# A change to a kernel

A Trainium2 kernel in Tile. Each change is traced through the code before it is run; then its result is given, and at the end why.

## The inputs

From the reference program:

~~~python
D_MODEL = 2048
BATCH = 1
SEQ = 256
DEPTH = 2
N_MEM = 256
N_MIXERS = 2
N_DIFF_LAYERS = (DEPTH + 1) // 2
N_MLA_LAYERS = DEPTH // 2
ROPE_THETA = 500000.0
Q_BLOCK = 128
EPS = 1e-6
DA_HEAD_DIM = 128
DA_HEADS = D_MODEL // (2 * DA_HEAD_DIM)
DA_ROT = DA_HEAD_DIM // 4
MLA_NOPE = 128
MLA_ROPE = 64
MLA_V = 128
MLA_HEADS = D_MODEL // MLA_V
MLA_Q_LORA = D_MODEL // 4
MLA_KV_LORA = D_MODEL // 4
CA_HEADS = 4
CA_HEAD_DIM = 128
D_FF = 4 * D_MODEL
kernel_name = "hybrid_diffattn_mla_memxattn_sqrelu"
_drawn_inputs = setup_inputs
def setup_inputs(seed: int = 0) -> dict:
    key = jax.random.key(seed)
    ks = jax.random.split(key, 22)
    D = D_MODEL
    return {
        "x": _normal(ks[0], (BATCH, SEQ, D), 1.0),
        "mem": _normal(ks[1], (BATCH, N_MEM, D), 1.0),
        "positions": jnp.broadcast_to(jnp.arange(SEQ, dtype=jnp.int32), (BATCH, SEQ)),
        "attn_norm": _gain(ks[2], (DEPTH, D)),
        "cross_norm": _gain(ks[3], (DEPTH, D)),
        "mlp_norm": _gain(ks[4], (DEPTH, D)),
        "mem_norm": _gain(ks[5], (D,)),
        "final_norm": _gain(ks[6], (D,)),
        "da_wqkv": _normal(ks[7], (N_DIFF_LAYERS, D, 3 * D), D ** -0.5),
        "da_lambda": _normal(ks[8], (N_DIFF_LAYERS, 4, DA_HEAD_DIM), 0.1),
        "da_subln": _gain(ks[9], (N_DIFF_LAYERS, 2 * DA_HEAD_DIM)),
        "da_wo": _normal(ks[10], (N_DIFF_LAYERS, D, D), D ** -0.5),
        "mla_wdown": _normal(ks[11], (N_MLA_LAYERS, D, MLA_Q_LORA + MLA_KV_LORA + MLA_ROPE), D ** -0.5),
        "mla_q_norm": _gain(ks[12], (N_MLA_LAYERS, MLA_Q_LORA)),
        "mla_kv_norm": _gain(ks[13], (N_MLA_LAYERS, MLA_KV_LORA)),
        "mla_wuq": _normal(ks[14], (N_MLA_LAYERS, MLA_Q_LORA, MLA_HEADS * (MLA_NOPE + MLA_ROPE)), MLA_Q_LORA ** -0.5),
        "mla_wukv": _normal(ks[15], (N_MLA_LAYERS, MLA_KV_LORA, MLA_HEADS * (MLA_NOPE + MLA_V)), MLA_KV_LORA ** -0.5),
        "mla_wo": _normal(ks[16], (N_MLA_LAYERS, MLA_HEADS * MLA_V, D), (MLA_HEADS * MLA_V) ** -0.5),
        "ca_wq": _normal(ks[17], (DEPTH, D, CA_HEADS * CA_HEAD_DIM), D ** -0.5),
        "ca_wkv": _normal(ks[18], (DEPTH, D, 2 * CA_HEADS * CA_HEAD_DIM), D ** -0.5),
        "ca_wo": _normal(ks[19], (DEPTH, CA_HEADS * CA_HEAD_DIM, D), (CA_HEADS * CA_HEAD_DIM) ** -0.5),
        "mlp_wup": _normal(ks[20], (DEPTH, D, D_FF), D ** -0.5),
        "mlp_wdown": _normal(ks[21], (DEPTH, D_FF, D), D_FF ** -0.5),
    }
def setup_inputs(seed=0):
    import zlib
    import numpy as np
    out = dict(_drawn_inputs(seed))
    spreads = {}
    factors = {'cross_norm': 8.0,
     'mlp_norm': 2.703,
     'mem_norm': 8.0,
     'final_norm': 2.789,
     'da_subln': 3.83,
     'mla_q_norm': 8.0,
     'mla_kv_norm': 8.0}
    for name, (base, spread) in spreads.items():
        noise = np.random.default_rng([zlib.crc32(name.encode()), seed]).standard_normal(out[name].shape)
        drawn = base * np.exp(spread * noise) if base else spread * noise
        out[name] = __import__('jax').numpy.asarray(drawn.astype(out[name].dtype))
    for name, factor in factors.items():
        out[name] = (out[name] * factor).astype(out[name].dtype)
    return out
~~~

## The kernel

This version passes the check below. Parts that the changes do not touch are left out, as marked.

~~~python
import math
from contextlib import ExitStack
import numpy as np
import concourse.bass as bass
import concourse.tile as tile
from concourse import mybir
from concourse._compat import with_exitstack
F32 = mybir.dt.float32
F32R = mybir.dt.float32r
I32 = mybir.dt.int32
AF = mybir.ActivationFunctionType
ALU = mybir.AluOpType
AX = mybir.AxisListType
P = 128
D = 2048
S = 256
NT = 2
# ... lines 18 to 27 stand in the diff
SC_DA = 1.0 / math.sqrt(128)
SC_MLA = 1.0 / math.sqrt(192)
SC_CA = 1.0 / math.sqrt(128)
DA_ROT, MLA_ROPE = 32, 64
NF = DA_ROT // 2 + MLA_ROPE // 2
G_ATTN, G_CROSS, G_MLP, G_MEM, G_Q, G_KV, G_SUB, NG = 0, 32, 64, 96, 112, 116, 120, 122
C_ID, C_MASK, C_FREQ, NC_ = 0, 128, 256, 256 + NF
@with_exitstack
def trunk(ctx, tc, x, xT, mem, memT, positions, gcols, gfinal, lam_vecs, consts, W, out):
    nc = tc.nc
    def pool(name, bufs, space=None):
        kw = {"space": space} if space else {}
        return ctx.enter_context(tc.tile_pool(name=name, bufs=bufs, **kw))
    keep = pool("keep", 1)
    wraw = pool("wraw", RAWS)
    whalf = pool("whalf", 4)
    units = pool("units", 12)
    work = pool("work", 2)
    small = pool("small", 3)
    banks = pool("banks", 8, bass.MemoryType.PSUM)
    serial = [0]
    def nm(s):
        serial[0] += 1
        return f"{s}_{serial[0]}"
    def unit():
        return units.tile([P, 2, 4, S], F32R, tag="unit", name=nm("unit"))
    def bank(tag="ax"):
        return banks.tile([P, CH], F32, tag="bank", name=nm(tag))
    clock = [0.0]
    side = []
    free_banks = [4]
    class Task:
        def __init__(self, gen):
            self.gen = gen
            self.done = False
            self.waits = None
            self.ready = clock[0]
            self.serial = serial[0]
            side.append(self)
            self.step()
        def step(self):
            try:
                d = next(self.gen)
            except StopIteration:
                self.done = True
                side.remove(self)
                return
            if isinstance(d, Task):
# ... lines 76 to 81 left out
                if not self.waits.done:
                    return math.inf
                self.waits = None
                self.ready = clock[0]
            return self.ready
    def pump():
        while True:
            now = [t for t in side if t.due() <= clock[0]]
            if not now:
                return
            min(now, key=lambda t: (t.ready, t.serial)).step()
    def need(tasks):
        for task in tasks:
            while not task.done:
                nxt = min(side, key=lambda t: (t.due(), t.serial))
                clock[0] = max(clock[0], nxt.due())
                nxt.step()
    class Held:
        def __init__(self, tile):
            self.tile = tile
            self.tasks = []
        def run(self, gen):
            self.tasks.append(Task(gen))
            return self
        def get(self, half, kk, t):
            return self.tile[:, half, kk, t * P : (t + 1) * P]
        def __getitem__(self, i):
            return self.tile[i]
    def side_bank():
        while not free_banks[0]:
            yield 0.5
        free_banks[0] -= 1
        return bank()
    def give_back():
        free_banks[0] += 1
    def mmul(o, stationary, moving, start, stop, alone=True):
        n = 1
        for d in moving.shape[1:]:
            n *= d
        clock[0] += max(0.11, n / 2400 + 0.0133)
        return nc.tensor.matmul(o, stationary, moving, start=start, stop=stop, skip_group_check=not alone)
    def flip(o, src):
        clock[0] += 0.109
        nc.tensor.transpose(o, src, ident)
    def f32(ap):
        return ap.bitcast(F32)
    def load(dst, src, queue=None):
        tc.keep_in_program_order((queue or nc.sync).dma_start(dst, src))
# ... lines 130 to 135 stand in the diff
        raw = raw_tile()
        n = 4 * width
        m = n // loads
        for i in range(loads):
            load(raw[:, i * m : (i + 1) * m], src[:, i * m : (i + 1) * m], queue)
        return halves_of(raw, n, pieces)
    class split_pieces:
# ... lines 143 to 148 stand in the diff
            if at == 0:
# ... lines 150 to 156 stand in the diff
        split = split_pieces(raw, n, pieces)
        for _ in range(pieces):
            split.next()
        return split.halves
    plan = []
    ready = []
    begun = []
    AHEAD = 4
    def fill():
        while len(ready) < AHEAD and plan:
            job = plan.pop(0)
            if callable(job) and job not in begun:
                job.begin()
            if plan and callable(plan[0]):
                begun.append(plan[0])
                plan[0].begin()
            if callable(job):
                ready.append(job())
            else:
                name, i, width = job
                ready.append(split_weights(W[name][i, :, : 4 * width], width))
    taken = [0]
    hooks = {}
    def take():
        fill()
        got = ready.pop(0)
        fill()
        taken[0] += 1
        if taken[0] in hooks:
            for hook in hooks[taken[0]]:
                hook()
        return got
    def unit_part(o, a, h, hi, lo, t, first, last):
        width = o.shape[-1]
        for k in range(2):
            kk = 2 * h + k
            ah, al = a.get(0, kk, t), a.get(1, kk, t)
            wh = hi[:, k * width : (k + 1) * width]
            wl = lo[:, k * width : (k + 1) * width]
            mmul(o, ah, wh, first and kk == 0, False)
            mmul(o, ah, wl, False, False)
            mmul(o, al, wh, False, last and kk == 3)
        pump()
    def matmul_chunk(acts, width=CH, turns=False):
        ps = [bank("mm") for _ in range(NT)]
        n = len(acts)
        def part(u, h, hi, lo, t):
            unit_part(ps[t][:, :width], acts[u], h, hi, lo, t, u == 0, u == n - 1)
        def ready_unit(u):
            need(acts[u].tasks)
        for u in range(n - 2 if turns else n):
            for h, (hi, lo) in enumerate(take()):
                ready_unit(u)
                for t in range(NT):
                    part(u, h, hi, lo, t)
        if turns:
# ... lines 213 to 215 left out
            for t in range(NT):
                for p in parts:
                    part(*p, t)
        return ps
    def chunk_T(acts, dst):
        ps = [bank("mm") for _ in range(2)]
# ... lines 222 to 234 left out
                        mmul(o, hi[:, at], al, False, False, False)
                        mmul(o, lo[:, at], ah, False, last, False)
                pump()
        def task():
            for p in range(2):
                pair_T(dst, p, ps[p])
            yield T_TURN
        dst.run(task())
    def pair_T(dst, p, ps):
        hi = dst[:, 0, 2 * p : 2 * p + 2, :]
        src = ps.rearrange("p (h q) -> p h q", h=2)
        nc.scalar.copy(hi, src)
        nc.vector.tensor_tensor(dst[:, 1, 2 * p : 2 * p + 2, :], src, f32(hi), ALU.subtract)
    def mm3(o, sh, sl, mh, ml, start, stop):
        mmul(o, sh, mh, start, False)
        mmul(o, sh, ml, False, False)
        mmul(o, sl, mh, False, stop)
    const = work.tile([P, NC_], F32, tag="ev", name="const", padded_shape=[P, CH], bufs=EVS)
    g = keep.tile([P, NG], F32, name="g")
    pos = keep.tile([P, NT], I32, name="pos")
    lamv = work.tile([P, 4, P], F32, tag="ev", name="lamv", bufs=EVS)
    xs = [keep.tile([P, D], F32, name=f"x{t}") for t in range(NT)]
    identr = keep.tile([P, P], F32R, name="identr")
    ident = f32(identr)
    maskr = keep.tile([P, P], F32R, name="maskr")
    mhalf = keep.tile([P, 1], F32, name="mhalf")
    nc.vector.memset(mhalf, -0.5)
    def split(dst, t, src):
        n = src.shape[1]
        hi = dst[:, 0, :n, t * P : (t + 1) * P]
        nc.scalar.copy(hi, src)
        nc.vector.tensor_tensor(dst[:, 1, :n, t * P : (t + 1) * P], src, f32(hi), ALU.subtract)
    def scaled(src, cols):
        tmp = work.tile([P, 4, P], F32, tag="ev", name=nm("xg"), bufs=EVS)
        nc.vector.tensor_tensor(tmp, src, cols.unsqueeze(2).broadcast_to([P, 4, P]), ALU.mult)
        return tmp
    def transpose4(src, pt):
        for k in range(4):
            flip(pt[:, k * P : (k + 1) * P], src[:, k * P : (k + 1) * P])
        return pt.rearrange("p (k t) -> p k t", k=4)
    def given_unit(src, u, gcol, pieces=None):
        dst = Held(unit())
        rows = raw_tile().rearrange("p (k t) -> p k t", t=S)
        for k, n in ((0, 1), (1, 1), (2, 2)) if pieces else ((0, 2), (2, 2)):
            load(rows[:, k : k + n], src[:, 4 * u + k : 4 * u + k + n, :])
            if pieces and k == 0:
                load(g, gcols)
            for i in range(k, k + n):
# ... lines 283 to 293 stand in the diff
        nc.vector.tensor_scalar(r[:, :n], ss, 1.0 / count, EPS, ALU.mult, ALU.add)
        nc.gpsimd.tensor_tensor(r[:, :n], r[:, :n], mhalf.broadcast_to([P, n]), ALU.pow)
        return r
    def row_norm(ss, count):
        tot = small.tile([P, 1], F32, tag="tot", name=nm("tot"))
        nc.vector.tensor_reduce(tot, ss, AX.X, ALU.add)
        return rsqrt_mean(tot, 1, count)
    def times(r, c, keep_name):
        o = small.tile([P, 1], F32, tag="times", name=nm(keep_name))
        nc.vector.tensor_scalar(o, r, c, None, ALU.mult)
        return o
    class Stream:
        def __init__(self, gcol):
            self.gcol = gcol
            self.units = {}
            self.ss = [small.tile([P, 4], F32, tag="ss", name=nm("ss"), bufs=6) for _ in range(NT)]
        def feed(self, c, t, ps):
            if c not in self.units:
                self.units[c] = Held(unit())
            xc = xs[t][:, c * CH : (c + 1) * CH]
            def task():
                sum_squares(self.ss[t][:, c : c + 1], xc)
                yield T_ADD
                pt = transpose4(xc, ps)
                split(self.units[c], t, scaled(pt, g[:, self.gcol + 4 * c : self.gcol + 4 * c + 4]))
                yield T_TURN
            self.units[c].run(task())
        def done(self):
            self.rstd = [row_norm(self.ss[t], D)[:, 0:1] for t in range(NT)]
            return [self.units[c] for c in range(4)]
    class Forms(Stream):
        def __init__(self, gcol):
            super().__init__(gcol)
            self.raw = [raw_tile().rearrange("p (k t) -> p k t", t=P) for _ in range(NT)]
            self.forms = {}
        def form(self, key):
            if key not in self.forms:
                self.forms[key] = Held(unit().rearrange("p a k (h t) -> p a (k h) t", t=P))
            return self.forms[key]
        def pieces(self, key):
            f = self.form(key)
            return f.tasks, lambda half, kk: f[:, half, kk]
        def halves(self, key, x, src):
            f = self.form(key)
            hi = f[:, 0, 4 * x : 4 * x + 4]
            nc.scalar.copy(hi, src)
            nc.vector.tensor_tensor(f[:, 1, 4 * x : 4 * x + 4], src, f32(hi), ALU.subtract)
        def feed(self, c, t, ps):
            xc = xs[t][:, c * CH : (c + 1) * CH]
            def task():
# ... lines 344 to 346 left out
                rows = self.raw[t][:, 4 * c : 4 * c + 4]
                cols = g[:, self.gcol + 4 * c : self.gcol + 4 * c + 4]
                nc.vector.tensor_tensor(rows, pt, cols.unsqueeze(2).broadcast_to([P, 4, P]), ALU.mult)
# ... lines 350 to 352 left out
        def sums(self):
# ... lines 354 to 356 left out
            for x in range(2):
                views = [self.raw[t][:, 8 * h + 4 * x : 8 * h + 4 * x + 4] for t in range(NT) for h in range(2)]
# ... lines 359 to 361 left out
        def sums_of(self, x, a11, a12, a21, a22):
            for key, o, p, q, op in (
                ("s1", a22, a21, a22, ALU.subtract), ("s3", a21, a11, a21, ALU.subtract),
                ("s2", a22, a22, a11, ALU.subtract), ("s4", a12, a12, a22, ALU.add),
# ... lines 366 to 369 left out
        def done(self):
            self.rstd = [row_norm(self.ss[t], D)[:, 0:1] for t in range(NT)]
            keys = ("s1", "s2", "s3", "s4")
            task = Task(self.sums())
            for key in keys:
                self.form(key).tasks.append(task)
            return self
        def unit_of(self, u):
            return FormUnit(self, u)
    class GivenForms(Forms):
        def __init__(self, units):
            self.units = units
            self.forms = {}
            task = Task(self.sums())
            for key in ("s1", "s2", "s3", "s4"):
                self.form(key).tasks.append(task)
        def sums(self):
            for x in range(2):
                rows = f32(unit()).rearrange("p a k t -> p (a k) t")
                for h in range(2):
                    part = self.units[2 * h + x].tile
                    in_turn(nc.vector.tensor_tensor(rows[:, 4 * h : 4 * h + 4], f32(part[:, 0]), f32(part[:, 1]), ALU.add))
                    yield T_TURN
                views = [rows[:, 4 * h : 4 * h + 4, t * P : (t + 1) * P] for t in range(NT) for h in range(2)]
                for _ in self.sums_of(x, *views):
                    yield T_TURN
        def pieces(self, key):
            if key in self.forms:
                return super().pieces(key)
            t, h = key
            return [], lambda half, kk: self.units[2 * h + kk // 4].get(half, kk % 4, t)
    class FormUnit:
        def __init__(self, forms, u):
            self.tiles = [forms.form((t, u // 2)) for t in range(NT)]
            self.at = 4 * (u % 2)
            self.tasks = [k for f in self.tiles for k in f.tasks]
        def get(self, half, kk, t):
            return self.tiles[t][:, half, self.at + kk]
    def add_residual(t, c, ps):
        xc = xs[t][:, c * CH : (c + 1) * CH]
        nc.vector.tensor_tensor(xc, xc, ps, ALU.add)
    def evacuate(ps, scale):
        e = work.tile([P, CH], F32, tag="ev", name=nm("ev"), bufs=EVS)
        nc.scalar.activation(e[:, : ps.shape[1]], ps, AF.Copy, scale=scale)
        return e
    def rope(view, cos, sin, heads, half):
        a, b = view[:, :, 0:half], view[:, :, half : 2 * half]
# ... lines 417 to 430 stand in the diff
                yield 0.5
            e = evacuate(ps, scale() if given else scale)
            if rot:
                cos, sin, heads, half = rot
                rope(e.rearrange("p (h d) -> p h d", h=heads), cos, sin, heads, half)
            yield T_ROT + given_wait if rot else T_EV
            b = ps
            if spare:
                b = yield from side_bank()
            split(dst, t, transpose4(e, b))
            if spare:
                give_back()
            yield T_TURN
        dst.run(task())
    def values(ps, t, scale, dst):
        hi = dst[:, 0, 2 * t : 2 * t + 2, :].rearrange("p a b -> p (a b)")
        lo = dst[:, 1, 2 * t : 2 * t + 2, :].rearrange("p a b -> p (a b)")
        if scale is None:
            nc.scalar.copy(hi, ps)
            nc.vector.tensor_tensor(lo, ps, f32(hi), ALU.subtract)
            return
        nc.scalar.activation(hi, ps, AF.Copy, scale=scale)
        nc.vector.scalar_tensor_tensor(lo, ps, scale, f32(hi), ALU.mult, ALU.subtract)
    def val(v, half, kb, lo, n):
        return v[:, half, 2 * kb : 2 * kb + 2, :].rearrange("p a b -> p (a b)")[:, lo : lo + n]
    def softmax(sb, n, scale=None):
        w = CH // n
        nmax = small.tile([P, 4], F32, tag="nmax", name=nm("nmax"))
        ssum = small.tile([P, 4], F32, tag="ssum", name=nm("ssum"))
        pr = work.tile([P, CH], F32, tag="ev", name=nm("p"), bufs=EVS)
        nc.vector.tensor_reduce(nmax[:, :n], sb.rearrange("p (n k) -> p n k", n=n), AX.X, ALU.max, negate=True)
        if scale is not None:
            nc.vector.tensor_scalar(nmax[:, :n], nmax[:, :n], scale, None, ALU.mult)
        for i in range(n):
            nc.scalar.activation(
                pr[:, i * w : (i + 1) * w], sb[:, i * w : (i + 1) * w], AF.Exp,
                bias=nmax[:, i : i + 1], scale=1.0 if scale is None else scale, accum_out=ssum[:, i : i + 1],
            )
        rs = small.tile([P, 4], F32, tag="rsum", name=nm("rsum"))
        nc.vector.reciprocal(rs[:, :n], ssum[:, :n])
        return pr, rs
    def prob_T(src, n, pt):
        for i in range(n):
            flip(pt[:, i * P : (i + 1) * P], src[:, i * P : (i + 1) * P])
        o = raw_tile().bitcast(F32R)[:, : 2 * CH].rearrange("p (a c) -> p a c", a=2)
        nc.scalar.copy(o[:, 0, : n * P], pt[:, : n * P])
        nc.vector.tensor_tensor(o[:, 1, : n * P], pt[:, : n * P], f32(o[:, 0, : n * P]), ALU.subtract)
# ... lines 478 to 492 left out
    def attend4(score_pairs, inputs, v, dst, causal, row_scale=None):
        pTs = [raw_tile().bitcast(F32R).rearrange("p (a b c d) -> p a b c d", a=2, b=2, c=2) for _ in range(2)]
        def probs(t, heads, nk):
            sb = yield from side_bank()
            scores(sb, [score_pairs(h, nk) for h in heads], nk, t, False)
            if causal:
                view = sb[:, : len(heads) * nk].rearrange("p (m k) -> p m k", m=len(heads))[:, :, t * P :]
                nc.vector.tensor_tensor(view, view, f32(maskr).unsqueeze(1).broadcast_to([P, len(heads), P]), ALU.add)
            pr, rs = softmax(sb, len(heads), row_scale and row_scale[t])
            nc.vector.tensor_tensor(
                pr.rearrange("p (h k) -> p h k", k=nk), pr.rearrange("p (h k) -> p h k", k=nk),
                rs[:, : len(heads)].unsqueeze(2).broadcast_to([P, len(heads), nk]), ALU.mult,
# ... lines 505 to 508 left out
            for p in range(heads[0] // 2, heads[-1] // 2 + 1):
                at = (2 * p - heads[0]) * nb
                src = pt[:, at : at + 2 * nb].rearrange("p (h b) q -> p h b q", b=nb)
                hi = pTs[p][:, 0, :, :nb, t * P : (t + 1) * P]
                nc.scalar.copy(hi, src)
                nc.vector.tensor_tensor(pTs[p][:, 1, :, :nb, t * P : (t + 1) * P], src, f32(hi), ALU.subtract)
# ... lines 515 to 565 left out
    def attend_diff(q, k, v, dst, coef, subcols, slack):
        def block(t, heads, out):
            nk = (t + 1) * P
            sb = yield from side_bank()
            comps = [s for h in heads for s in (2 * h, 2 * h + 1)]
            scores(sb, [[(q, s, k[:, 0, s, :nk], k[:, 1, s, :nk])] for s in comps], nk, t, True)
            n = 2 * len(heads)
            pr, rs = softmax(sb, n)
            nc.vector.tensor_tensor(rs[:, :n], rs[:, :n], coef[:, :n], ALU.mult)
            a = work.tile([P, S], F32, tag="a", name=nm("a"))
            for i in range(len(heads)):
# ... lines 577 to 579 left out
                nc.vector.tensor_scalar(ai, p1, rs[:, 2 * i + 1 : 2 * i + 2], None, ALU.mult)
                nc.vector.scalar_tensor_tensor(ai, p0, rs[:, 2 * i : 2 * i + 1], ai, ALU.mult, ALU.add)
# ... lines 582 to 591 left out
            for i, h in enumerate(heads):
# ... lines 593 to 598 left out
        def normed(t, blocks, out):
# ... lines 600 to 602 left out
            ss = small.tile([P, 2], F32, tag="ss2", name=nm("ss2"))
# ... lines 604 to 606 left out
            os = work.tile([P, CH], F32, tag="ev", name=nm("os"), bufs=EVS)
            for h in range(2):
                nc.scalar.activation(os[:, h * S : (h + 1) * S], po[:, h * S : (h + 1) * S], AF.Copy, scale=r[:, h : h + 1])
            yield T_NORM + slack
            pt = transpose4(os, po)
            for i in range(4):
                hi = dst[:, 0, i, t * P : (t + 1) * P]
                nc.scalar.activation(hi, pt[:, i], AF.Copy, scale=subcols[:, i : i + 1])
                nc.vector.scalar_tensor_tensor(dst[:, 1, i, t * P : (t + 1) * P], pt[:, i], subcols[:, i : i + 1], f32(hi), ALU.mult, ALU.subtract)
# ... lines 616 to 640 left out
        plan.extend(j for line in mlp_lines[l] for item in line for j in item.jobs)
# ... lines 642 to 654 left out
    class Seven:
# ... lines 656 to 659 left out
        def __init__(self, name, chunk, b=None):
            self.name, self.chunk, self.b = name, chunk, b
            self.raw = {}
# ... lines 663 to 665 left out
        def fetch(self, i, j, x):
            raw = raw_tile()
            load(raw, self.source(i, j, x))
            return raw
        def begin(self, p, x):
            r, other = self.raw, None
# ... lines 672 to 678 left out
            if other is not None:
                in_turn(nc.vector.tensor_tensor(r[p, x], r[p, x], other, ALU.add))
        def added(self, o, block, x):
            tc.keep_in_program_order(nc.gpsimd.dma_start(o, self.source(*block, x), accum_op=ALU.add))
        def spent(self, p, x):
            if p in self.ADDED:
                after, block = self.ADDED[p]
                self.raw[after, x] = self.raw[p, x]
                self.added(self.raw[p, x], block, x)
        def job(self, p, x):
            def run():
                split = split_pieces(self.raw[p, x], 4 * CH, 2)
# ... lines 691 to 698 left out
        def products(self, a, u, copied, out):
            p, x = u
            tasks, form = a.pieces(self.A[p])
# ... lines 702 to 716 left out
            def add(o, p, q, op=ALU.add):
                nc.vector.tensor_tensor(o, p, q, op)
            def row(tag):
                return work.tile([P, CH], F32, tag="ev", name=nm(tag), bufs=EVS)
            c, b = copied, self.banks
            if p in ("p1", "p5"):
                c[p] = row(p)
                nc.scalar.copy(c[p], o)
            elif p == "p2":
                out(0, 0, o, row("r"))
            elif p == "p6":
                u2, c22 = c["p1"], c["p5"]
                u3, c12 = row("u3"), row("c12")
                add(u2, b["p6"], u2)
                add(c12, b["p3"], u2, ALU.subtract)
                out(0, 1, c12, c12)
                add(u3, b["p7"], u2)
                add(c22, c22, u3, ALU.subtract)
                out(1, 1, c22, c22)
                c["u3"] = u3
            elif p == "p4":
                u3 = c["u3"]
                add(u3, b["p4"], u3)
                out(1, 0, u3, u3)
    class Chained(Seven):
        def begin(self, p, x):
            r = self.raw
            if p in self.B:
                r[p, x] = self.fetch(*self.B[p], x)
            elif p == "p5":
                r[p, x], r["p7", x] = r["p1", x], self.fetch(0, 1, x)
                in_turn(nc.vector.tensor_tensor(r[p, x], r[p, x], r["p7", x], ALU.add))
        def spent(self, p, x):
            if p == "p5":
                self.added(self.raw["p7", x], (1, 1), x)
# ... lines 752 to 773 left out
        line, rest = first[:6], first[6:] + rest
        pairs = []
        held = None
# ... lines 777 to 788 left out
            if p == "p3" and extra > 0 and n > 6:
                line.append(rest.pop(0))
                extra -= 1
            line += [x1, rest.pop(0)]
        line += rest[:2] + held + rest[2:]
        return line, down(MLP_BLOCKS - 1)
    mlp_lines = {l: mlp_line(l) for l in range(2)}
    def diff_line(gi):
        values_of = lambda g: [("da_wqkv", 12 * g + 8 + u, CH) for u in range(4)]
        others = values_of(0) if gi == 0 else [("da_wo", 4 * c + gi - 1, CH) for c in range(4)]
        others = [Item(None, None, [job]) for job in others + values_of(gi + 1)]
        seven = Chained("da_wqkv", 3 * (gi + 1)).items()
        line, others = (others[:1], others[1:]) if gi else (others[:2], others[2:])
        for n in (1, 1, 1, 0, 1, 2, 1) if gi else (1, 1, 0, 0, 1, 2, 1):
            line += seven[:2] + others[:n]
            del seven[:2], others[:n]
        return line
    diff_lines = [diff_line(gi) for gi in range(3)]
    plan_k("da_wqkv", 8)
    for line in diff_lines:
        plan.extend(j for item in line for j in item.jobs)
    plan_rows("da_wo", 2)
    plan_k("ca_wkv0", 4)
    plan_rows("da_wo", 3)
    plan_cross(0)
    plan_mlp(0)
    plan_k("mla_wdown", 8, 3 * P)
    plan_k("mla_wdown_end", 4, 320)
    def plan_q(gi):
        plan.append(("mla_uq_rope", gi, 256))
        plan.append(("mla_uq", gi, CH))
    plan_q(0)
    for gi in range(4):
        if gi > 1:
            plan_rows("mla_wo", gi - 2)
        if gi == 0:
            plan_q(1)
        plan_k("mla_ukv", 2, start=2 * gi)
        if 0 < gi < 3:
            plan_q(gi + 1)
    plan_rows("mla_wo", 2)
    plan_k("ca_wkv1", 4)
    plan_rows("mla_wo", 3)
    plan_cross(1)
    plan_mlp(1)
    first = raw_tile()
    for i in range(4):
        load(first[:, i * CH : (i + 1) * CH], W["da_wqkv"][0][:, i * CH : (i + 1) * CH], nc.scalar)
# ... lines 837 to 843 stand in the diff
        nc.tensor.matmul(idle, blank[:, :P], blank, start=True, stop=True)
# ... lines 845 to 850 stand in the diff
        if 0 < u < 3:
            ready.append(split_weights(W["da_wqkv"][u], CH, loads=2))
            plan.pop(0)
    posf = keep.tile([P, NT], F32, name="posf")
    cos = keep.tile([P, NT, NF], F32, name="cos")
    sin = keep.tile([P, NT, NF], F32, name="sin")
    ang, turn = (
        work.tile([P, 4, 32], F32, tag=f"rope{i}", name=n, bufs=1)
        .rearrange("p a b -> p (a b)")[:, : NT * NF].rearrange("p (t f) -> p t f", t=NT)
        for i, n in enumerate(("ang", "turn"))
    )
    lp = work.tile([P, 2, P], F32, tag="a", name="lp")
    ls = keep.tile([P, 2], F32, name="ls")
    coef = keep.tile([P, 4], F32, name="coef")
    gsub = keep.tile([P, 4], F32, name="gsub")
    gq = keep.tile([P, 4], F32, name="gq")
    def x_pieces(at, n):
        for t, c in [(t, c) for t in range(NT) for c in range(4)][at : at + n]:
            xc = xs[t][:, c * CH : (c + 1) * CH]
            load(xc, x[t * P : (t + 1) * P, c * CH : (c + 1) * CH])
            sum_squares(norm.ss[t][:, c : c + 1], xc)
    def first_norm():
        x_pieces(6, 2)
        load(lamv, lam_vecs)
        norm.rstd = [row_norm(norm.ss[t], D)[:, 0:1] for t in range(NT)]
        da_scales.append(keep2(norm.rstd, SC_DA, "rq"))
        da_scales.append(keep2(norm.rstd, 1.0, "r1"))
        lambdas()
    def tables():
        nc.vector.tensor_copy(posf, pos)
        for t in range(NT):
            nc.vector.tensor_scalar(ang[:, t], const[:, C_FREQ : C_FREQ + NF], posf[:, t : t + 1], None, ALU.mult)
        MAGIC = 1.5 * 2.0**23
        PI_LE = 3.1415925
        nc.vector.tensor_scalar(turn, ang, 1.0 / (2.0 * math.pi), MAGIC, ALU.mult, ALU.add)
        nc.vector.tensor_scalar(turn, turn, MAGIC, None, ALU.subtract)
        for part in (6.28125, 0.0019350051879882812, 2.0 * math.pi - 6.28125 - 0.0019350051879882812):
            nc.vector.scalar_tensor_tensor(ang, turn, -part, ang, ALU.mult, ALU.add)
        nc.vector.tensor_scalar(ang, ang, PI_LE, -PI_LE, ALU.min, ALU.max)
        nc.scalar.activation(sin, ang, AF.Sin)
        nc.vector.tensor_scalar(turn, ang, math.pi / 2.0, -2.0 * math.pi, ALU.is_gt, ALU.mult)
        nc.vector.scalar_tensor_tensor(ang, ang, math.pi / 2.0, turn, ALU.add, ALU.add)
        nc.vector.tensor_scalar(ang, ang, PI_LE, -PI_LE, ALU.min, ALU.max)
        nc.scalar.activation(cos, ang, AF.Sin)
        nc.scalar.copy(identr, const[:, C_ID : C_ID + P])
        nc.scalar.copy(maskr, const[:, C_MASK : C_MASK + P])
    def lambdas():
        lv = lamv.rearrange("p (a b) d -> p a b d", b=2)
        nc.vector.tensor_tensor(lp, lv[:, :, 0, :], lv[:, :, 1, :], ALU.mult)
        nc.vector.tensor_reduce(ls, lp, AX.X, ALU.add)
        nc.scalar.activation(ls, ls, AF.Exp)
        nc.vector.memset(coef, 1.0)
        nc.vector.tensor_tensor(coef[:, 1:2], ls[:, 1:2], ls[:, 0:1], ALU.subtract)
        nc.vector.tensor_scalar(coef[:, 1:2], coef[:, 1:2], -LAMBDA_INIT, None, ALU.add)
        nc.vector.tensor_copy(coef[:, 3:4], coef[:, 1:2])
        for i in range(2):
            nc.vector.tensor_scalar(gq[:, 2 * i : 2 * i + 2], g[:, G_Q + 2 * i : G_Q + 2 * i + 2], SC_MLA, None, ALU.mult)
            nc.vector.tensor_scalar(gsub[:, 2 * i : 2 * i + 2], g[:, G_SUB : G_SUB + 2], 1.0 - LAMBDA_INIT, None, ALU.mult)
    mem_rstd = []
    def mem_norm():
        for t in range(NT):
            ss = small.tile([P, 4], F32, tag="ss", name=nm("ss"), bufs=6)
            rows = raw_tile()
# ... lines 914 to 917 left out
            k = keep.tile([P, 1], F32, name=nm("memr"))
            nc.vector.tensor_copy(k, r[:, 0:1])
            mem_rstd.append(k)
    def keep2(rs, scale, tag):
        o = []
        for t in range(NT):
            k = small.tile([P, 1], F32, tag=tag, name=nm(tag), bufs=4)
            nc.vector.tensor_scalar(k, rs[t], scale, None, ALU.mult)
            o.append(k)
        return o
    def mem_keys(m):
        mk = Held(unit())
        ps = matmul_chunk(m)
        for t in range(NT):
            heads_T(ps[t], t, mem_rstd[t], mk)
# ... lines 933 to 935 left out
        ps = matmul_chunk(m, turns=True)
# ... lines 937 to 960 left out
        held = ahead.pop(0) + project_kv(0)
# ... lines 962 to 988 left out
    def mlp(l, norm, gnext):
# ... lines 990 to 993 left out
        def out(b, c, t, src, r, wait):
# ... lines 995 to 997 left out
            def task():
                nc.scalar.activation(r, src, AF.Relu, scale=rstd[t])
# ... lines 1000 to 1006 left out
        def finish_chunk(of, ps, nxt):
            for t in range(NT):
                if of.kind == "up":
                    r = work.tile([P, CH], F32, tag="ev", name=nm("ev"), bufs=EVS)
# ... lines 1011 to 1019 left out
        def run(line, nxt=None):
# ... lines 1021 to 1045 left out
        line, end = mlp_lines[l]
# ... lines 1047 to 1057 left out
    da_scales = []
# ... lines 1059 to 1065 left out
    hooks[1] = (tables_in,)
    hooks[2] = (lambda: x_pieces(2, 2), tables, forms_of_x,)
    hooks[3] = (lambda: x_pieces(4, 2),)
    hooks[4] = (first_norm,)
    hd = DA_ROT // 2
    def rotation(t):
        return cos[:, t, :hd], sin[:, t, :hd], 4, hd
    def chunk_steps(units_in, finish):
        n = len(units_in)
        ps = [bank("mm") for _ in range(NT)]
        for u, act in enumerate(units_in):
            need(act.tasks)
            for h, (hi, lo) in enumerate(take()):
                for t in range(NT):
                    unit_part(ps[t], act, h, hi, lo, t, u == 0, u == n - 1)
            if u == n - 1:
                finish(ps)
            yield
    def value_steps(dst):
        def finish(ps):
            v = unit()
            for t in range(NT):
                values(ps[t], t, da_scales[1][t], v)
            dst.append(v)
        yield from chunk_steps(acts, finish)
    def output_steps(o):
        for c in range(4):
            def finish(ps):
                for t in range(NT):
                    add_residual(t, c, ps[t])
            yield from chunk_steps([o], finish)
    def rotated_T(src, r, t, i, dst, free):
        nc.scalar.activation(r, src, AF.Copy, scale=da_scales[i][t])
        rope(r.rearrange("p (h d) -> p h d", h=4), *rotation(t))
        def task():
            yield T_ROT + 4.0
            while not free():
                yield 0.5
            b = yield from side_bank()
            split(dst, t, transpose4(r, b))
            give_back()
            yield T_TURN
        dst.run(task())
    def attend_group(q, k, v, slack):
        o = Held(unit())
        attend_diff(q, k, lambda: v[0] if v else None, o, coef, gsub, slack)
        return o
    q, k = Held(unit()), Held(unit())
# ... lines 1114 to 1120 stand in the diff
        o = attend_group(q, k, v, 5.0)
        nq, nk, nv = Held(unit()), Held(unit()), []
        other = value_steps(v) if gi == 0 else output_steps(before)
        other_then = value_steps(nv)
        def produced(t, c, src, r, o=o, pair=(nq, nk)):
            rotated_T(src, r, t, c, pair[c], lambda: all(task.done for task in o.tasks))
        for item in line:
            if item.of is not None:
                item.of.products(made[0], item.u, copied, produced)
            elif next(other, 0) == 0:
                next(other_then)
        next(other_then, 0)
        q, k, v, before = nq, nk, nv, o
    free_banks[0] += 1
    o = attend_group(q, k, v, 0.0)
    m = []
    def memory_unit(c):
        if c == 1:
            mem_norm()
        m.append(given_unit(memT, c, G_MEM))
    project_group(before, each=memory_unit)
    mk = mem_keys(m)
    norm = Stream(G_CROSS)
    project_group(o, norm)
    norm = cross(0, norm, m, mk)
    norm = mlp(0, norm, G_ATTN + 16)
    acts = norm.done()
    rk = keep2(norm.rstd, 1.0, "r1")
    hm = MLA_ROPE // 2
    krope = Held(raw_tile().bitcast(F32R)[:, : 4 * S].rearrange("p (a k t) -> p a k t", a=2, k=2))
    LAT = 3 * P
    def latent_piece(es, at, ps, lo, n):
        for t in range(NT):
            nc.scalar.activation(es[t][:, at : at + n], ps[t][:, lo : lo + n], AF.Copy, scale=rk[t])
    def latent(es, gcols):
        dst = Held(unit())
        def task(t):
            yield T_LAT
            b = yield from side_bank()
            split(dst, t, scaled(transpose4(es[t], b), gcols))
            give_back()
            yield T_TURN
        for t in range(NT):
            ss = small.tile([P, 1], F32, tag="ssl", name=nm("ssl"))
            sum_squares(ss, es[t])
            r = rsqrt_mean(ss, 1, CH)
            nc.scalar.activation(es[t], es[t], AF.Copy, scale=r[:, 0:1])
            dst.run(task(t))
        return dst
    def latent_rows():
        return [work.tile([P, CH], F32, tag="ev", name=nm("lat"), bufs=EVS) for _ in range(NT)]
    eq, ekv = latent_rows(), latent_rows()
    ps = matmul_chunk(acts, LAT)
    latent_piece(eq, 0, ps, 0, LAT)
    ps = matmul_chunk(acts, LAT)
    latent_piece(eq, LAT, ps, 0, CH - LAT)
    latent_piece(ekv, 0, ps, CH - LAT, 2 * LAT - CH)
    cq = latent(eq, gq)
    ps = matmul_chunk(acts, 320)
    latent_piece(ekv, 2 * LAT - CH, ps, 0, 2 * P)
    ropes = []
    for t in range(NT):
        e = work.tile([P, 2, P], F32, tag="a", name=nm("kr"))
        nc.vector.memset(e, 0.0)
        nc.scalar.activation(e[:, 0, 0:64], ps[t][:, 2 * P : 2 * P + 64], AF.Copy, scale=rk[t])
        ropes.append(e)
    ckv = latent(ekv, g[:, G_KV : G_KV + 4])
    def shared_key():
        for t in range(NT):
            e = ropes[t]
            rope(e[:, 0:1, 0:64], cos[:, t, hd:], sin[:, t, hd:], 1, hm)
            nc.vector.tensor_copy(e[:, 1, 64:128], e[:, 0, 0:64])
        yield T_ROT
        b = yield from side_bank()
        for t in range(NT):
            pt = b[:, 2 * t * P : 2 * (t + 1) * P]
            for i in range(2):
                flip(pt[:, i * P : (i + 1) * P], ropes[t][:, i, :])
        for t in range(NT):
            split(krope, t, b[:, 2 * t * P : 2 * (t + 1) * P].rearrange("p (k t) -> p k t", k=2))
        give_back()
        yield T_TURN
    def project_q(gi):
        qr, q = Held(unit()[:, :, :2]), Held(unit())
        ps = matmul_chunk([cq], 256)
        def rotated(ps):
            es = []
            for t in range(NT):
                e = evacuate(ps[t][:, :256], 1.0)
                rope(e[:, :256].rearrange("p (h d) -> p h d", h=4), cos[:, t, hd:], sin[:, t, hd:], 4, hm)
                es.append(e)
            yield T_ROT
            b = yield from side_bank()
            for t in range(NT):
                pt = b[:, 2 * t * P : 2 * (t + 1) * P]
                for i in range(2):
                    flip(pt[:, i * P : (i + 1) * P], es[t][:, i * P : (i + 1) * P])
            for t in range(NT):
                split(qr, t, b[:, 2 * t * P : 2 * (t + 1) * P].rearrange("p (k t) -> p k t", k=2))
            give_back()
            yield T_TURN
        qr.run(rotated(ps))
        if gi == 0:
            krope.run(shared_key())
        chunk_T([cq], q)
        return [qr, q]
    def project_kv(gi):
        k, v = Held(unit()), unit()
        chunk_T([ckv], k)
        ps = matmul_chunk([ckv])
        for t in range(NT):
            values(ps[t], t, None, v)
        return [k, v]
    def attend_latent(held, o):
# ... lines 1235 to 1247 left out
    ss = [small.tile([P, 4], F32, tag="ss", name=nm("ss"), bufs=6) for _ in range(NT)]
    def finish(c, t, ps):
        cc = slice(c * CH, (c + 1) * CH)
        sum_squares(ss[t][:, c : c + 1], xs[t][:, cc])
        if c < 3:
            nc.gpsimd.tensor_tensor(xs[t][:, cc], xs[t][:, cc], gf[:, cc], ALU.mult)
            return
        r = row_norm(ss[t], D)
        for i in (3, 0, 1, 2):
            cc = slice(i * CH, (i + 1) * CH)
            y = xs[t][:, cc]
            if i == 3:
                nc.vector.scalar_tensor_tensor(y, y, r[:, 0:1], gf[:, cc], ALU.mult, ALU.mult)
            elif i == 2:
                nc.vector.tensor_scalar(y, y, r[:, 0:1], None, ALU.mult)
            else:
                nc.scalar.activation(y, y, AF.Copy, scale=r[:, 0:1])
# ... lines 1265 to 1335 left out
~~~

## The check

Each version is built for the chip and then run in the instruction-level simulator with its race detector on. The run must end, and the outputs must be finite and agree with the reference within bounds. A version can fail by a data race, a semaphore race, a deadlock, NaN or inf, wrong values, a read of memory that it has not written, or a refusal by the build. The simulator fills memory that was never written with NaN and refuses most reads of bytes that still belong to an earlier tile. Tile gives a tile its slot at its first write; tiles of one tag take their slots in the order in which the code first writes them, while other ready work may be reordered; a deadlock over slots is found when the kernel is built. The race detector takes semaphore waits and drains, with what follows from them, as order. Queue order serves between TensorE's matmuls and transposes, except in the row-tile case below; on another engine it does not order a compute instruction's write after an earlier compute instruction's read, whatever the distance. It also counts as data races, when nothing orders them, two engines on one PSUM bank and 32-partition quadrant, reads included; two matmuls from different row tiles of one tiling mode into one bank and quadrant; and two Pool instructions in which different Q7 cores both read or both write the same 16 partitions, the cores being counted from each operand's start partition. A wait on an engine's compute instruction covers its earlier compute instructions. Most reads of SBUF or PSUM bytes last written under another tensor's name are refused, padding included.

## Change 1, to the kernel above

~~~diff
--- before.py
+++ after.py
@@ -18,10 +18,10 @@
 CH = 512
 EPS = 1e-6
 WARM = 13
-RAWS = 7
+RAWS = 8
 MLP_BLOCKS = 8
 SEVEN = (1, 2, 3, 4, 5, 6, 7)
-EVS = 7
+EVS = 4
 T_EV, T_TURN, T_ROT, T_SM, T_SQ, T_ADD, T_NORM, T_LAT = 2.6, 2.6, 12.0, 6.5, 4.4, 2.2, 6.5, 6.0
 NEG = -1.0e30
 LAMBDA_INIT = 0.8 - 0.6 * math.exp(-0.3 * 0)
@@ -130,6 +130,8 @@
     def in_turn(ins):
         tc.stamp_issue_order_token(ins.ins, "weights")
         return ins
+    def opening(ins):
+        tc.stamp_issue_order_token(ins.ins, "opening")
     def raw_tile():
         return wraw.tile([P, 4 * CH], F32, tag="raw", name=nm("raw"))
     def split_weights(src, width, pieces=2, loads=1, queue=None):
@@ -143,6 +145,7 @@
         def __init__(self, raw, n, pieces):
             self.raw, self.n, self.m, self.i = raw, n, n // pieces, 0
             self.halves = []
+            self.placed = None
         def next(self):
             m, i = self.m, self.i
             at = i * m % (self.n // 2)
@@ -150,7 +153,9 @@
                 self.halves.append([whalf.tile([P, 2 * CH], F32R, tag=tag, name=nm(tag)) for tag in ("whi", "wlo")])
             hi, lo = (w[:, at : at + m] for w in self.halves[-1])
             r = self.raw[:, i * m : (i + 1) * m]
-            nc.scalar.copy(hi, r)
+            cast = nc.scalar.copy(hi, r)
+            if self.placed:
+                self.placed(cast)
             in_turn(nc.vector.tensor_tensor(lo, r, f32(hi), ALU.subtract))
             self.i += 1
     def halves_of(raw, n=4 * CH, pieces=2):
@@ -283,11 +288,13 @@
                 if pieces:
                     pieces.next()
                 raw, hi, gain = rows[:, i], dst[:, 0, i], g[:, gcol + 4 * u + i : gcol + 4 * u + i + 1]
-                nc.scalar.activation(hi, raw, AF.Copy, scale=gain)
+                part = nc.scalar.activation(hi, raw, AF.Copy, scale=gain)
+                if pieces:
+                    opening(part)
                 nc.vector.scalar_tensor_tensor(dst[:, 1, i], raw, gain, f32(hi), ALU.mult, ALU.subtract)
         return dst
     def sum_squares(acc, src):
-        junk = work.tile([P, CH], mybir.dt.bfloat16, tag="junk", name=nm("junk"), bufs=1)
+        junk = work.tile([P, CH], mybir.dt.bfloat16, tag="a", name=nm("junk"))
         nc.scalar.activation(junk[:, : src.shape[1]], src, AF.Square, accum_out=acc)
     def rsqrt_mean(ss, n, count, extra=None):
         r = small.tile([P, 4], F32, tag="rs", name=nm("rs"))
@@ -417,14 +424,13 @@
         c = cos.unsqueeze(1).broadcast_to([P, heads, half])
         s = sin.unsqueeze(1).broadcast_to([P, heads, half])
         m = [work.tile([P, heads, half], F32, tag=f"rope{i}", name=nm("rope"), padded_shape=[P, 4, 32], bufs=1) for i in range(2)]
-        n = [work.tile([P, heads, half], F32, tag=f"rope{i + 2}", name=nm("rope"), padded_shape=[P, 4, 32], bufs=1) for i in range(2)]
         e = nc.gpsimd
-        e.tensor_tensor(m[0], a, c, ALU.mult)
+        e.tensor_tensor(m[0], a, s, ALU.mult)
         e.tensor_tensor(m[1], b, s, ALU.mult)
-        e.tensor_tensor(n[0], b, c, ALU.mult)
-        e.tensor_tensor(n[1], a, s, ALU.mult)
-        e.tensor_tensor(a, m[0], m[1], ALU.subtract)
-        e.tensor_tensor(b, n[0], n[1], ALU.add)
+        e.tensor_tensor(a, a, c, ALU.mult)
+        e.tensor_tensor(b, b, c, ALU.mult)
+        e.tensor_tensor(a, a, m[1], ALU.subtract)
+        e.tensor_tensor(b, b, m[0], ALU.add)
     def heads_T(ps, t, scale, dst, rot=None, spare=False, given=None, given_wait=0.0):
         def task():
             while given and not given():
@@ -837,7 +843,7 @@
     plan.pop(0)
     warm = keep.tile([P, 1], F32, name="warm")
     nc.scalar.activation(warm, mhalf, AF.Exp)
-    blank = work.tile([P, CH], mybir.dt.bfloat16, tag="junk", name="blank", bufs=1)
+    blank = work.tile([P, CH], mybir.dt.bfloat16, tag="a", name="blank")
     nc.vector.memset(blank, 0.0)
     idle = bank()
     for _ in range(WARM):
@@ -845,6 +851,7 @@
     acts = []
     norm = Stream(G_ATTN)
     pieces = split_pieces(first, 4 * CH, 4)
+    pieces.placed = opening
     ready.append(pieces.halves)
     for u in range(4):
         acts.append(given_unit(xT, u, G_ATTN, pieces if u == 0 else None))
@@ -1114,7 +1121,7 @@
     for i, dst in enumerate((q, k)):
         ps = matmul_chunk(acts)
         for t in range(NT):
-            heads_T(ps[t], t, lambda i=i, t=t: da_scales[i][t], dst, rotation(t), given=lambda: da_scales, given_wait=8.0 if i else 12.0, spare=True)
+            heads_T(ps[t], t, lambda i=i, t=t: da_scales[i][t], dst, rotation(t), given=lambda: da_scales, given_wait=8.0 if i else 12.0 + 3.0 * t, spare=True)
     v, before, copied = [], None, {}
     free_banks[0] -= 1
     for gi, line in enumerate(diff_lines):
~~~

### Trace

1. Hunks in order.
 a. `RAWS` 7 to 8 and `EVS` 7 to 4: slots of tags "raw" (8 KiB) and "ev" (2 KiB).
 b. New `opening`, which stamps an issue-order token on an instruction.
 c. `split_pieces` gains `placed`; the ScalarE cast goes to it.
 d. `given_unit` stamps its ScalarE activation when `pieces` is given.
 e. `sum_squares`: `junk` moves from its own tag "junk" (bufs=1) to tag "a" of pool `work` (bufs 2).
 f. `rope`: the tiles of rope2 and rope3 go; a and b are updated in place.
 g. `blank` moves from tag "junk" to tag "a".
 h. `pieces.placed = opening` for the first weight tile.
 i. `given_wait` becomes `12.0 + 3.0 * t` for q.

2. Space per partition. "raw" adds 8192 B. "ev" loses 3 × 2048 = 6144 B. Tag "junk" goes, 512 bf16 = 1024 B. rope2 and rope3 go, each padded to [P, 4, 32] F32 = 512 B, so 1024 B. The "a" slots hold `[P, S]` F32 = 1024 B, and junk and blank are 1024 B too, so the slot does not grow. Sum: 8192 − 6144 − 1024 − 1024 = 0. No change in space.

3. Is the new `rope` still a rotation? m0 = a·s and m1 = b·s are taken from the old a and b. Then a = a·c and b = b·c, a = a·c − b·s, b = b·c + a·s. That equals the old result. All operands are SBUF tiles, legal on GpSimd. The in-place chain crosses instructions on Pool, where the Trainium skill's GPSIMD page warns that consecutive Pool instructions are not a barrier between Q7 cores. Each core here works on the same 16 partitions in every instruction, since all operands start at partition 0, and Tile adds the waits for the dependencies through the tiles. Closed.

4. Tokens. `opening(part)` uses `ins.ins`, the same form as `in_turn`. The stamped ScalarE instructions are the first cast pieces and the first unit's activations, in the code's own order: `pieces.next()` casts, then `part`. The cast reads `first`, loaded on the scalar queue; the activation reads `rows` and `g`. Neither needs a later stamped one. No cycle is visible. `if self.placed` is None for other splits. Closed.

5. `given_wait` only delays a side task in the code's clock. Task order changes; Tile still orders the data. Closed.

6. "ev" at 4 slots, at `latent_rows`. `eq` and `ekv` are four tiles, first written by the three `latent_piece` calls after the first two chunks. All four slots are then full. The fifth is `xg` in `scaled(transpose4(es[t], b), gcols)`. Does it wait on something behind it? Its write reads the bank that the flips of `es[t]` filled, and those flips are the last read of eq[0]. eq[0] is released before `xg` needs the slot. Closed for cq.

7. "ev" in `products`, at p6: u2 (p1), c22 (p5), the row of p2 if not yet turned, c12 and u3 make five. u3 is written after c12, and u2 cannot be freed before u3 is written. So u3 waits for the p2 row to be turned, and in the diff layer that turn is emitted only after `free()`, when the attention tasks are done. If an attention softmax were emitted after u3, its `pr` would wait behind u3 and the turn behind `pr`. Estimate for gi = 0: `n` (1, 1, 0, 0, 1, 2, 1) puts v after about 32 µs of matmuls, and p6, sixth of seven if the order follows its operands, near 59 µs. Attention after v needs T_NORM + 5.0 + T_TURN and left-out parts, about 20 µs. This is tight; the deciding lines of `block` and the product order are left out, so it stays open as a possible deadlock.

8. Tag "a" now serves `a`, `lp`, `kr`, `blank` and `junk` with 2 slots. Early trips: `blank` is freed after the 13 idle matmuls, a `junk` after its own ScalarE write, and `lp` after its reduce. None of these waits on a later "a" tile. Closed for the opening.

9. Tag "a" at the latent projection. The code there is `e = work.tile([P, 2, P], F32, tag="a", name=nm("kr"))`, then `nc.vector.memset(e, 0.0)`, for t = 0 and 1, with both kept in `ropes`. The memsets are the first writes, so kr0 and kr1 take both "a" slots. The next line is `ckv = latent(ekv, ...)`, which calls `sum_squares(ss, es[t])` at once. Its `junk` is a third "a" tile. Before the change it had its own slot. Who frees a slot?

10. The last reads of kr0 and kr1 are the flips `flip(pt[...], ropes[t][:, i, :])` in `shared_key`. That generator starts only in `project_q(0)` at `krope.run(shared_key())`, after `ckv = latent(...)` in the code. So `junk` for ekv[0] waits for flips that stand later in the code. Reordering of ready work could still rescue this if those flips needed nothing that stands behind `junk`.

11. What the `shared_key` flips need: rope on Pool, with cos and sin ready, the `tensor_copy`, and `b = yield from side_bank()`, a tile of tag "bank". Tiles of one tag are first written in code order. Which "bank" tiles come before it? The ckv tasks start inside `latent` and become due after T_LAT = 6.0. `shared_key` starts after `matmul_chunk([cq], 256)`, about 24 matmuls of 0.12 = 2.9 µs later, and is due T_ROT = 12.0 after that, near 14.9. `pump` and `need` both step the task that is due earlier. So the ckv tasks take their banks first, at about 6 against 14.9; a wait for `free_banks` is polled every 0.5 and would have to last about 9 µs to reverse this.

12. What the ckv banks need: their first write is `transpose4(es[t], b)` on ekv[t], after `nc.scalar.activation(es[t], es[t], AF.Copy, scale=r[:, 0:1])`. `r` comes from `rsqrt_mean(ss, ...)`, and `ss` is the accumulator output of the very Square activation that writes `junk`. So the cycle closes: junk for ekv[0] waits for a slot of kr0 or kr1; those wait for the `shared_key` flips; the flips' bank must be first written after the ckv task's bank; that bank's first write waits for `ss`, which waits for junk.

13. Could a later consumer break it? `project_kv(0)` calls `chunk_T([ckv], k)`, which needs ckv's tasks and stands behind the same wait. An earlier "a" user that frees a slot does not exist: both slots belong to kr0 and kr1, and the cq junks were written and freed before them. The cycle does not depend on engine timing, only on slots and code order.

14. Weighing. Space, the rope arithmetic, tokens and waits close. Step 7 is a possible slot deadlock with unseen lines. Steps 9 to 12 give a slot cycle on tag "a" that every schedule meets, and it is found while the kernel is built, before any value could differ. The forecast is a deadlock over the two "a" slots at the ckv latent norm.

Verdict before the run: it deadlocks (chance of passing: 5 in 100).

### Result

The version deadlocked.

~~~text
DeadlockException: Deadlock detected!
Tile junk_2008_10393 (needed by I-10394, InstActivation from kernel.py::298) is waiting for a slot of tag 'a' of pool 'work' (bufs=2); all of that tag's slots are held by kr_2004_10385, kr_2005_10388.
Tile whi_2018_10412 (needed by I-10414, InstTensorCopy from kernel.py::156) is waiting for a slot of tag 'whi' of pool 'whalf' (bufs=4); all of that tag's slots are held by whi_1995_10317, whi_1997_10321, whi_2000_10351, whi_2002_10355.
If the tiles on a line above must be live at the same time, raise bufs= for their tag or give some of them another tag.
  line 1340, in kernel: nc, arrays = build(*_layout(inputs))
  line 1335, in build: with tile.TileContext(nc, schedule_with_timeline_sim=True) as tc, tc.manual_schedule(engines={mybir.EngineType.PE}):
~~~

## Trying a fix

Steps 9 to 12 found it: junk_2008_10393 is the Square output for ekv, and kr_2004_10385 and kr_2005_10388 hold both "a" slots until the `shared_key` flips. The "whi" line likely follows from stalled matmuls. Running `latent(ekv, ...)` before the `kr` tiles keeps every resize.

~~~diff
--- before.py
+++ after.py
@@ -1186,4 +1186,5 @@
     ps = matmul_chunk(acts, 320)
     latent_piece(ekv, 2 * LAT - CH, ps, 0, 2 * P)
+    ckv = latent(ekv, g[:, G_KV : G_KV + 4])
     ropes = []
     for t in range(NT):
@@ -1192,5 +1193,4 @@
         nc.scalar.activation(e[:, 0, 0:64], ps[t][:, 2 * P : 2 * P + 64], AF.Copy, scale=rk[t])
         ropes.append(e)
-    ckv = latent(ekv, g[:, G_KV : G_KV + 4])
     def shared_key():
         for t in range(NT):
~~~

Both ekv junks now come before kr0 and kr1, and each frees its slot after its own Square, so the kr memsets can follow. Space is unchanged. The kr copies still read `ps` before any later bank is needed. The schedule had already passed the diff layer, which eases step 7. The remaining risk is four "ev" slots in the latent attention, whose lines are partly left out. Chance of passing: 83 in 100.

The patched version passed the check.

The run confirms the reordering: with `ckv = latent(...)` ahead of the `kr` tiles the build finishes and the check passes; it was not run on a chip. The patch cures the fault for the check and keeps every hunk, `EVS` = 4 included, though no hunk was tested alone. The `kr` memsets now wait for the ekv junks to free their slots. A new `sum_squares` call between the `kr` tiles and their flips would risk the same deadlock.

## Why change 1 failed

The deciding rule comes from the check: tiles of one tag are first written in the order in which the code writes them, into the slots that the tag has. Before the change, `junk` had a slot of its own under tag "junk", so the Square never waited for a `kr` row. Step 12's bank order is a likely link of the circle; `manual_schedule` on PE, shown by the message, would offer another if it keeps the TensorE instructions in code order.

On a chip. The build stops while the instructions are being ordered, so no program exists and nothing reaches a chip.

The trace in hindsight. The forecast was right, by the cause the message names. Steps 9 to 12 decided it, with step 12's bank order a likely link rather than a proven one. Step 7's doubt is answered for this check: the patched version keeps `EVS` = 4 and passes, so the possible "ev" deadlock in the diff layer does not occur. Its estimate, about 20 µs after v at 32 µs, so near 52 µs against 59 µs, rested on left-out lines. Recounted, step 2's space sum is 0, and step 11's 24 matmuls of 0.12 give 2.9.

To carry over. When a scratch tile is moved to a tag that other tiles use, list the tiles of that tag live at each of its calls. Where they fill the slots, check that the last use of at least one of them can be issued without the scratch tile's result.
